# A change to a kernel

A Trainium2 kernel in Tile for eight cores. Each change is traced through the code before it is run; then its result is given, and at the end why.

## The inputs

From the reference program:

~~~python
D_MODEL = 2048
BATCH = 1
SEQ = 512
DEPTH = 2
N_REC = (DEPTH + 1) // 2
N_ATT = DEPTH // 2
RG_WIDTH = 2048
RG_HEADS = 8
RG_BLOCK = RG_WIDTH // RG_HEADS
CONV_WIDTH = 4
RG_C = 8.0
HG_HEADS = 16
HG_DK = 128
HG_DV = 128
HG_QK = HG_HEADS * HG_DK
HG_WIDTH = HG_HEADS * HG_DV
HG_CHUNK = 64
REC_IN = 2 * RG_WIDTH + 2 * HG_QK + 2 * HG_WIDTH
REC_OUT = RG_WIDTH + HG_WIDTH
REC_SPLITS = (RG_WIDTH, 2 * RG_WIDTH, 2 * RG_WIDTH + HG_QK,
              2 * RG_WIDTH + 2 * HG_QK, 2 * RG_WIDTH + 2 * HG_QK + HG_WIDTH)
ATT_HEADS = 8
ATT_DH = 128
ATT_QK = ATT_HEADS * 2 * ATT_DH
ATT_WIDTH = ATT_HEADS * 2 * ATT_DH
ATT_IN = 2 * ATT_QK + 2 * ATT_WIDTH
ATT_SPLITS = (ATT_QK, 2 * ATT_QK, 2 * ATT_QK + ATT_WIDTH)
ATT_BLOCK = 128
ROPE_DIM = ATT_DH // 4
ROPE_THETA = 500000.0
NORM_EPS = 1e-6
SUBLN_EPS = 1e-5
kernel_name = 'hybrid_rglru_hgrn2_diffattn'
_drawn_inputs = setup_float32
def setup_float32(seed: int = 0) -> dict:
    key = jax.random.key(0)
    ks = jax.random.split(key, 24)
    f32 = jnp.float32
    def nrm(k, shape, scale):
        return jax.random.normal(k, shape, f32) * scale
    u = jax.random.uniform(ks[10], (N_REC, RG_WIDTH), f32, 0.9, 0.999)
    a0 = u ** (1.0 / RG_C)
    rg_lambda = jnp.log(a0) - jnp.log1p(-a0)
    return {
        'x': nrm(ks[0], (BATCH, SEQ, D_MODEL), 1.0),
        'rec_norm': 1.0 + nrm(ks[1], (N_REC, D_MODEL), 0.01),
        'rec_w_in': nrm(ks[2], (N_REC, D_MODEL, REC_IN), D_MODEL ** -0.5),
        'rg_conv_w': nrm(ks[3], (N_REC, CONV_WIDTH, RG_WIDTH), CONV_WIDTH ** -0.5),
        'rg_conv_b': nrm(ks[4], (N_REC, RG_WIDTH), 0.01),
        'rg_w_gate_a': nrm(ks[5], (N_REC, RG_HEADS, RG_BLOCK, RG_BLOCK), RG_BLOCK ** -0.5),
        'rg_b_gate_a': nrm(ks[6], (N_REC, RG_WIDTH), 0.01),
        'rg_w_gate_x': nrm(ks[7], (N_REC, RG_HEADS, RG_BLOCK, RG_BLOCK), RG_BLOCK ** -0.5),
        'rg_b_gate_x': nrm(ks[8], (N_REC, RG_WIDTH), 0.01),
        'rg_lambda': rg_lambda,
        'hg_lb': nrm(ks[11], (N_REC, HG_QK), 0.5),
        'hg_out_norm': 1.0 + nrm(ks[12], (N_REC, HG_DV), 0.01),
        'rec_w_out': nrm(ks[13], (N_REC, REC_OUT, D_MODEL), REC_OUT ** -0.5),
        'att_norm': 1.0 + nrm(ks[14], (N_ATT, D_MODEL), 0.01),
        'att_w_in': nrm(ks[15], (N_ATT, D_MODEL, ATT_IN), D_MODEL ** -0.5),
        'att_q_norm': 1.0 + nrm(ks[16], (N_ATT, ATT_DH), 0.01),
        'att_k_norm': 1.0 + nrm(ks[17], (N_ATT, ATT_DH), 0.01),
        'att_lambda': nrm(ks[18], (N_ATT, 4, ATT_DH), 0.1),
        'att_sub_norm': 1.0 + nrm(ks[19], (N_ATT, 2 * ATT_DH), 0.01),
        'att_w_out': nrm(ks[20], (N_ATT, ATT_WIDTH, D_MODEL), ATT_WIDTH ** -0.5),
    }
def setup_float32(seed=0):
    import zlib
    import numpy as np
    out = dict(_drawn_inputs(seed))
    spreads = {}
    factors = {'rec_norm': 7.506,
     'rg_b_gate_a': 8.0,
     'rg_b_gate_x': 8.0,
     'hg_out_norm': 8.0,
     'att_norm': 8.0,
     'att_q_norm': 8.0,
     'att_k_norm': 8.0,
     'att_lambda': 2.699,
     'att_sub_norm': 8.0}
    for name, (base, spread) in spreads.items():
        noise = np.random.default_rng([zlib.crc32(name.encode()), seed]).standard_normal(out[name].shape)
        drawn = base * np.exp(spread * noise) if base else spread * noise
        out[name] = __import__('jax').numpy.asarray(drawn.astype(out[name].dtype))
    for name, factor in factors.items():
        out[name] = (out[name] * factor).astype(out[name].dtype)
    return out
def setup_inputs():
    return {k: jnp.asarray(v).astype(jnp.bfloat16) for k, v in setup_float32(0).items()}
~~~

## The kernel

This version passes the check below. Parts that the changes do not touch are left out, as marked.

~~~python
import math
import numpy as np
import concourse.bass as bass
from concourse.libnrt import PhysicalAddress, get_dma_mask_from_physical, logical_to_physical_core_id
from concourse import mybir
AF = mybir.ActivationFunctionType
OP = mybir.AluOpType
AX = mybir.AxisListType
BF = mybir.dt.bfloat16
F16 = mybir.dt.float16
F32 = mybir.dt.float32
U8 = mybir.dt.uint8
T = 512
D = 2048
GROUPS = [list(range(8))]
LAM_INIT = 0.8 - 0.6 * math.exp(-0.3)
HSCALE = 1.0 / 16.0
XSC = 64.0
def input_shard_spec():
    ax = ("core_a", "core_b", "hbm")
    return {
        "x": (None, ax, None),
        "rg_conv_w": (None, None, ax),
        "rg_conv_b": (None, ax),
        "rg_w_gate_a": (None, ax, None, None),
        "rg_b_gate_a": (None, ax),
        "rg_w_gate_x": (None, ax, None, None),
        "rg_b_gate_x": (None, ax),
        "rg_lambda": (None, ax),
        "rec_w_out": (None, None, ax),
        "att_norm": (None, ax),
        "att_w_out": (None, None, ax),
    }
def _level_masks():
    s = np.arange(128)[:, None]
    ms = []
    h = 1
    while h <= 32:
        n = np.arange(64)[None, :] // h
        ms.append((s // (2 * h) == n) & ((s // h) % 2 == 0))
        h *= 2
    return np.concatenate(ms, 1).astype(np.uint8)
def _rope_tables():
    half = 16
    inv = 500000.0 ** (-np.arange(0, 32, 2, dtype=np.float64) / 32)
    ang = np.arange(T, dtype=np.float64)[:, None] * inv
    cos, sin = np.cos(ang), np.sin(ang)
    cc = np.concatenate([cos, cos], 1)
    ss = np.concatenate([-sin, sin], 1)
    tab = np.stack([cc, ss], 1)
    tab = tab.reshape(4, 128, 2, 32).transpose(1, 0, 2, 3)
    return np.ascontiguousarray(tab).astype(np.float32).reshape(128, 256)
def kernel(tc, ins, outs):
# ... lines 54 to 56 left out
    V, S, G, PE, SY = nc.vector, nc.scalar, nc.gpsimd, nc.tensor, nc.sync
    out = outs[0]
    x = ins["x"]
    ET = mybir.EngineType
    bf = ml_dtypes.bfloat16
# ... lines 62 to 65 left out
    with contextlib.ExitStack() as es:
        cst = es.enter_context(tc.tile_pool(name="cst", bufs=1))
        wp = es.enter_context(tc.tile_pool(name="wp", bufs=1))
        psA = es.enter_context(tc.tile_pool(name="psA", bufs=4, space=bass.MemoryType.PSUM))
        psB = es.enter_context(tc.tile_pool(name="psB", bufs=4, space=bass.MemoryType.PSUM))
        l0 = es.enter_context(contextlib.ExitStack())
        w0 = l0.enter_context(tc.tile_pool(name="w0", bufs=1))
        def mm_ps():
            return psA.tile([128, 512], F32, name="mm", tag="mm")
        def aux_ps(dt=F32, n=512):
            return psB.tile([128, n], dt, name="aux", tag="aux")
        wz = cst.tile([128, 512], BF, name="wz")
        V.memset(wz[:], 0.0)
        ident = cst.tile([128, 128], BF, name="ident")
        prow = cst.tile([16, 128], BF, name="prow")
        prow2 = cst.tile([128, 128], BF, name="prow2")
        lamrow = cst.tile([2, 128], BF, name="lamrow")
        xs = w0.tile([128, D], BF, name="xs", tag="s4", bufs=6)
        pida = S.partition_id()
        SY.dma_start(out=xs[0:64, 0:512], in_=x[0, :, 0:512])
        SY.dma_start(out=prow[0:16, :], in_=ins["rec_norm"][0, :].rearrange("(k p) -> k p", p=128))
        SY.dma_start(out=xs[0:64, 512:D], in_=x[0, :, 512:D])
        ones_bf = cst.tile([128, 128], BF, name="ones_bf")
        V.memset(ones_bf[:], 1.0)
        V.memset(xs[64:128, :], 0.0)
        G.affine_select(out=ident[:], in_=ones_bf[:], pattern=[[-1, 128]], compare_op=OP.is_equal, fill=0.0, base=0, channel_multiplier=1)
        pid = SY.partition_id()
        w_in = ins["rec_w_in"]
        gw = {}
        def wload(name, gi, halves=1, w_t=None):
            if w_t is None:
                w_t = wp.tile([128, 16, 256], BF, name=f"w_{name}", tag="w8", bufs=6)
            v = w_in[0, :, bass.ds(pid * 256 + gi * 2048, 256)].rearrange("(k p) c -> p k c", p=128)
            n = 16 // halves
            for i in range(halves):
                SY.dma_start(out=w_t[:, i * n:(i + 1) * n, :], in_=v[:, i * n:(i + 1) * n, :])
            gw[name] = w_t
        w_f = wp.tile([128, 16, 256], BF, name="w_f", tag="w8", bufs=6)
        wf_v = w_in[0, :, bass.ds(pid * 256 + 3 * 2048, 256)].rearrange("(k p) c -> p k c", p=128)
        gw["f"] = w_f
        def wf_piece(i):
            SY.dma_start(out=w_f[:, 4 * i:4 * i + 4, :], in_=wf_v[:, 4 * i:4 * i + 4, :])
        S.dma_start(out=w_f[:, 0:4, :], in_=w_in[0, :, bass.ds(pida * 256 + 3 * 2048, 256)].rearrange("(k p) c -> p k c", p=128)[:, 0:4, :])
        SY.dma_start(out=w_f[:, 4:6, :], in_=wf_v[:, 4:6, :])
        SY.dma_start(out=lamrow[:], in_=ins["rg_lambda"][0, :].rearrange("(m p) -> m p", p=128))
        SY.dma_start(out=w_f[:, 6:8, :], in_=wf_v[:, 6:8, :])
        warmt = cst.tile([1, 1], F32, name="warmt")
        S.activation(warmt[:], ones_bf[0:1, 0:1], AF.Square)
        def vec_rows(r0, ap, n):
            SY.dma_start(out=prow2[r0:r0 + n, :], in_=ap)
        def load_rows():
            vec_rows(16, ins["rg_conv_w"][0, :, :].rearrange("t (m p) -> (t m) p", p=128), 8)
            vec_rows(24, ins["rg_conv_b"][0, :].rearrange("(m p) -> m p", p=128), 2)
            vec_rows(26, ins["rg_b_gate_a"][0, :].rearrange("(m p) -> m p", p=128), 2)
            vec_rows(28, ins["rg_b_gate_x"][0, :].rearrange("(m p) -> m p", p=128), 2)
            vec_rows(30, ins["hg_out_norm"][0:1, :], 1)
            vec_rows(31, ins["att_norm"][0, :].rearrange("(m p) -> m p", p=128), 2)
        NR = 33
        w_at = ins["att_w_in"]
        w_q = wp.tile([128, 16, 256], BF, name="w_q", tag="w8", bufs=6)
        wq_v = w_in[0, :, bass.ds(pid * 256 + 2 * 2048, 256)].rearrange("(k p) c -> p k c", p=128)
        identh = cst.tile([128, 128], F16, name="identh")
        V.tensor_copy(identh[:], ident[:])
        nhalf = cst.tile([128, 4], F32, name="nhalf")
        G.memset(nhalf[:], -0.5)
        def const_col(v, name):
            t_ = cst.tile([128, 1], F32, name=name)
            V.memset(t_[:], v)
            return t_
        splr = cst.tile([128, 128], BF, name="splr")
        V.memset(splr[:], 0.0)
        dg = cst.tile([128, 64], F16, name="dg")
# ... lines 138 to 143 left out
        def warm(n, w=512):
            for _ in range(n):
                wps = mm_ps()
                PE.matmul(wps[:, 0:w], lhsT=wz[:, 0:128], rhs=wz[:, 0:w], start=True, stop=True)
        class Coll:
            def __init__(self, dsts, extra=0, **kw):
                self.st = contextlib.ExitStack()
                self.cc = self.st.enter_context(tc.collective(replica_groups=GROUPS, shared_outs=list(dsts), sems=len(dsts) + extra, **kw))
                self.dsts = list(dsts)
                self.i = 0
            def send(self, src, pat="R p f -> S p R f", i=None, **kw):
                i = self.i if i is None else i
                d, s = self.dsts[i], self.cc.sems[i]
                if pat is None:
                    inc = self.cc.remote_dma_broadcast_einops(d, src, remote_sem=s, rearrange="R p (S f) -> S p R f")
                else:
                    inc = self.cc.remote_dma_broadcast_einops(d, src, remote_sem=s, repeat=pat, **kw)
                self.cc.wait_inc(s, inc, acquire=[d])
                self.i += 1
            def close(self):
                self.st.close()
        hTq = [wp.tile([128, 4096], F16, name=f"hT{i}", tag="h8", bufs=2) for i in range(2)]
        hTd = [w0.tile([128, 8, 512], F16, name=f"hTd{i}") for i in range(2)]
        xo = w0.tile([128, 8, 128], BF, name="xo")
        xt = w0.tile([128, 16, 64], BF, name="xt")
        xog = w0.tile([128, 2, 8, 64], F16, name="xog")
        rsb = w0.tile([128, 8, 64], F16, name="rsb")
        XC = [(2 * c, 2 * c + 2) for c in range(8)]
        NXC = len(XC)
        def hTc(c):
            k0, k1 = XC[c]
            return hTq[k0 // 8][:, (k0 % 8) * 512:((k1 - 1) % 8 + 1) * 512].rearrange("p (r k t) -> p r k t", r=8, t=64)
        cx = Coll([hTc(c).rearrange("p r k t -> p r (k t)") for c in range(NXC)] + [rsb[:], xo[:]])
        def hT(k):
            for c, (k0, k1) in enumerate(XC):
                if k0 <= k < k1:
                    return hTc(c)[:, :, k - k0, :]
        warm(4)
        warm(2, 128)
        grec = cst.tile([128, 16], F32, name="grec")
        ss = cst.tile([64, 3], F32, name="ss")
        rstd = cst.tile([64, 1], F32, name="rstd")
        sq1 = w0.tile([64, 1024], BF, name="sq1", tag="mx", bufs=4)
        sq2 = w0.tile([64, 1024], BF, name="sq2", tag="mx", bufs=4)
        hs = w0.tile([128, 16, 64], F16, name="hs")
        tps = []
        def xT(c):
            k0, k1 = XC[c]
            tp = aux_ps(F32, 256)
            for k in range(k0, k1):
                PE.matmul(tp[:, (k - k0) * 64:(k - k0) * 64 + 64], lhsT=xs[:, k * 128:(k + 1) * 128], rhs=ident[:, 0:64], start=True, stop=True)
            tps.append(tp)
        def xsend(c):
            k0, k1 = XC[c]
            n = k1 - k0
            V.tensor_tensor(hs[:, k0:k1, :], tps[c][:, 0:n * 64].rearrange("p (q t) -> p q t", q=n), grec[:, k0:k1].unsqueeze(2).to_broadcast([128, n, 64]), OP.mult)
            cx.send(hs[:, k0:k1, :].rearrange("p k t -> p (k t)"))
        def xcopy(c):
            k0, k1 = XC[c]
            V.tensor_copy(xt[:, k0:k1, :], tps[c][:, 0:(k1 - k0) * 64].rearrange("p (q t) -> p q t", t=64))
        def wf_gate(i, k):
            S.activation(w_f[0:1, i, 0:1], hs[0:1, k, 0:1], AF.Copy)
            SY.dma_start(out=w_f[:, i:i + 2, :], in_=wf_v[:, i:i + 2, :])
        xT(0)
        xT(1)
        p_ps = aux_ps(BF, 128)
# ... lines 210 to 221 left out
        S.activation(sq2[:, 0:576], xs[0:64, 1024:1600], AF.Square, accum_out=ss[:, 1:2])
        S.activation(w_f[0:1, 10, 0:1], hs[0:1, 7, 0:1], AF.Copy)
        for k in (10, 12, 14):
            SY.dma_start(out=w_f[:, k:k + 2, :], in_=wf_v[:, k:k + 2, :])
        S.activation(sq2[:, 576:1024], xs[0:64, 1600:2048], AF.Square, accum_out=ss[:, 2:3])
        warm(2)
        warm(1, 256)
        def f_chunk(c):
            k0, k1 = XC[c]
            for m in range(2):
                for k in range(k0, k1):
                    PE.matmul(f_ps[m][:].rearrange("p (r t) -> p r t", r=8), lhsT=gw["f"][:, k, m * 128:(m + 1) * 128], rhs=hT(k), start=(k == 0), stop=(k == 15))
        f_ps = [mm_ps() for _ in range(2)]
        f_chunk(0)
        ms = cst.tile([64, 1], F32, name="ms")
# ... lines 237 to 256 left out
        rsl = cst.tile([128, 64], F16, name="rsl")
        def proj_cm(name, m, mid=None):
            ps = mm_ps()
            for k in range(16):
                if k == 8 and mid is not None:
                    mid()
                if name in ("f", "q"):
                    PE.matmul(ps[:].rearrange("p (r t) -> p r t", r=8), lhsT=gw[name][:, k, m * 128:(m + 1) * 128], rhs=hT(k), start=(k == 0), stop=(k == 15))
                else:
                    PE.matmul(ps[:], lhsT=gw[name][:, k, m * 128:(m + 1) * 128], rhs=hTd[k // 8][:, k % 8, :], start=(k == 0), stop=(k == 15))
            return ps
        def big(name, dt=F32):
            return w0.tile([128, 1024], dt, name=name, tag="s4", bufs=6)
        def half(m):
            return slice(m * 512, (m + 1) * 512)
        for c in range(1, NXC):
            f_chunk(c)
            if c == 4:
                rp = aux_ps(F32, 64)
                PE.matmul(rp[:, 0:64], lhsT=ones_bf[:], rhs=dg[:], start=True, stop=True)
                V.tensor_copy(rsl[:], rp[:, 0:64])
                cx.send(rsl[:])
                S.activation(w_q[0:1, 4, 0:1], rsl[0:1, 0:1], AF.Copy)
        Sall = w0.tile([128, 5248], F16, name="Sall")
        G.memset(prow2[:], 0.0)
        for i in range(1, 4):
            SY.dma_start(out=w_q[:, 4 * i:4 * i + 4, :], in_=wq_v[:, 4 * i:4 * i + 4, :])
        gw["q"] = w_q
        lvlm = cst.tile([128, 6, 64], U8, name="lvlm")
        load_rows()
        SY.dma_start(out=lvlm[:], in_=c_lvl[:, :].rearrange("p (a b) -> p a b", a=6))
        wload("x", 0)
        wga = cst.tile([128, 2, 256], BF, name="wga")
        wgx = cst.tile([128, 2, 256], BF, name="wgx")
        SY.dma_start(out=wga[:], in_=ins["rg_w_gate_a"][0, 0, :, :].rearrange("(k p) c -> p k c", p=128))
        SY.dma_start(out=wgx[:], in_=ins["rg_w_gate_x"][0, 0, :, :].rearrange("(k p) c -> p k c", p=128))
        wload("rg", 1)
        wload("hg", 5)
        wload("v", 4)
        wo = wp.tile([128, 32, 256], BF, name="wo")
        SY.dma_start(out=wo[:, 0:16, :], in_=ins["rec_w_out"][0, 0:2048, :].rearrange("(k p) c -> p k c", p=128))
        SY.dma_start(out=wo[:, 16:32, :], in_=ins["rec_w_out"][0, 2048:4096, :].rearrange("(k p) c -> p k c", p=128))
        maskb_t = cst.tile([128, 512], BF, name="maskb_t")
        SY.dma_start(out=maskb_t[:], in_=c_maskb[:, :])
        rope = cst.tile([128, 4, 2, 32], F32, name="rope")
        SY.dma_start(out=rope[:], in_=c_rope[:, :].rearrange("p (a b c) -> p a b c", a=4, b=2))
        gqk = cst.tile([128, 2, 128], BF, name="gqk")
        for i, nm in enumerate(("att_q_norm", "att_k_norm")):
            SY.dma_start(out=gqk[:, i, :], in_=ins[nm][0, :].partition_broadcast(128))
        gsub = cst.tile([128, 256], BF, name="gsub")
        SY.dma_start(out=gsub[:], in_=ins["att_sub_norm"][0, :].partition_broadcast(128))
        alam = cst.tile([128, 4, 128], BF, name="alam")
        SY.dma_start(out=alam[:], in_=ins["att_lambda"][0, :, :].rearrange("a b -> (a b)").partition_broadcast(128).rearrange("p (a b) -> p a b", a=4))
        awo = wp.tile([128, 16, 256], BF, name="awo")
        SY.dma_start(out=awo[:], in_=ins["att_w_out"][0, :, :].rearrange("(k p) c -> p k c", p=128))
        Tt = big("Tt")
        KG = big("KG")
        rsf = rsb[:].rearrange("p r t -> p (r t)")
        def rscale(ps):
            t_ = w0.tile([128, 512], F32, name="cacc", tag="cacc", bufs=2)
            V.tensor_tensor(t_[:], ps[:], rsf, OP.mult)
            return t_
        def hdense(c):
            k0, k1 = XC[c]
            V.tensor_tensor(hTd[k0 // 8][:, k0 % 8:(k1 - 1) % 8 + 1, :].rearrange("p k (r t) -> p k r t", r=8), hTc(c).rearrange("p r k t -> p k r t"), rsb[:].unsqueeze(1).to_broadcast([128, k1 - k0, 8, 64]), OP.mult)
        for c in range(4):
            hdense(c)
# ... lines 324 to 329 left out
        sp4 = cst.tile([128, 2], F32, name="sp4")
        sp4n = cst.tile([128, 2], F32, name="sp4n")
        qs = big("qs")
        QF = big("QF")
        qk = w0.tile([128, 1024], BF, name="qk", tag="mx", bufs=4)
        q_ps = [mm_ps() for _ in range(2)]
        def q_mm(m, k0, k1):
            for k in range(k0, k1):
                PE.matmul(q_ps[m][:].rearrange("p (r t) -> p r t", r=8), lhsT=w_q[:, k, m * 128:(m + 1) * 128], rhs=hT(k), start=(k == 0), stop=(k == 15))
        q_mm(0, 0, 4)
        q_mm(1, 0, 4)
        for m in range(2):
            q_mm(m, 4, 16)
            ps = q_ps[m]
            if m == 0:
                p_ps3 = aux_ps(F32, 128)
                PE.matmul(p_ps3[:, 0:2], lhsT=splr[:], rhs=ident[:, 0:2], start=True, stop=True)
                V.tensor_scalar(sp4[:], p_ps3[:, 0:2], 4.0, None, OP.mult)
                V.tensor_scalar(sp4n[:], p_ps3[:, 0:2], -4.0, None, OP.mult)
# ... lines 349 to 352 left out
        p_ps2 = aux_ps(F32, 128)
        PE.matmul(p_ps2[:, 0:NR], lhsT=prow2[:], rhs=ident[:, 0:NR], start=True, stop=True)
        pc = cst.tile([128, NR], F32, name="pc")
        V.tensor_copy(pc[:], p_ps2[:, 0:NR])
        cw = lambda tap, m: pc[:, 16 + tap * 2 + m:17 + tap * 2 + m]
        cb = lambda m: pc[:, 24 + m:25 + m]
        hb = cst.tile([128, 4], F32, name="hb")
        V.tensor_scalar(hb[:], pc[:, 26:30], 0.5, None, OP.mult)
        gatt = cst.tile([128, 2], F32, name="gatt")
        V.tensor_scalar(gatt[:], pc[:, 31:33], HSCALE, None, OP.mult)
        cx.send(xt[:].rearrange("p k t -> p (k t)"), pat=None)
        cx.close()
        man.close()
        man.enter_context(tc.manual_schedule(engines={ET.PE, ET.Activation, ET.Pool, ET.SP}))
        es.enter_context(man)
        Sv1 = Sall[:, 128:5248].rearrange("p (b c) -> p b c", c=1280)
        Svb = Sall[:, 0:5120].rearrange("p (b c) -> p b c", c=640)
        dcol = w0.tile([128, 8], F32, name="dcol")
        def diag_level():
            dps = aux_ps(F32, 8)
            for b in range(8):
                PE.matmul(dps[:, b:b + 1], lhsT=qk[:, b * 128:b * 128 + 128], rhs=ones_bf[:, 0:1], start=True, stop=True)
            V.tensor_copy(dcol[:], dps[:])
        def diag_copy(b0, b1):
            for b in range(b0, b1):
                S.activation(Svb[:, b, 0:128], identh[:], AF.Copy, scale=dcol[:, b:b + 1])
        lv = {"T": Tt, "tn": 1024, "mx": None}
        def level_prep(h):
            n = 1024 // (2 * h)
            mx = w0.tile([128, 1024], BF, name="mxl", tag="mx", bufs=4)
            mv = mx[:].rearrange("p (n two h) -> p n two h", two=2, h=h)
            kv = KG[:].rearrange("p (n two h) -> p n two h", two=2, h=h)
            qv = QF[:].rearrange("p (n two h) -> p n two h", two=2, h=h)
            S.activation(mv[:, :, 0, :], kv[:, :, 0, :], AF.Copy)
            G.tensor_copy(mv[:, :, 1, :], qv[:, :, 1, :])
            if h < 256:
# ... lines 389 to 392 left out
                Tn = w0.tile([128, 512], F32, name="Tn", tag="Tn", bufs=2)
# ... lines 394 to 396 left out
        def level_mm(h, mx):
            if h <= 64:
# ... lines 399 to 401 left out
                for b in range(8):
                    PE.matmul(ps[:, b * 64:b * 64 + 64].rearrange("p (n h) -> p n h", h=h), lhsT=mx[:, b * 128:b * 128 + 128], rhs=mv[:, b * nb:(b + 1) * nb, 1, :], start=True, stop=True)
                if h == 64:
                    V.tensor_copy(Svb[0:64, :, 64:128], ps[0:64, :].rearrange("p (b c) -> p b c", c=64))
# ... lines 406 to 426 left out
        def level_step():
            if pend:
                level_mm(*pend.pop(0))
            if hs:
                h = hs.pop(0)
                pend.append((h, level_prep(h)))
        xc = [w0.tile([128, 512], F16, name=f"xc{m}") for m in range(2)]
        def conv(m, ps):
            cacc = w0.tile([128, 512], F32, name="cacc", tag="cacc", bufs=2)
            S.activation(cacc[:], ps[:], AF.Identity, scale=cw(3, m), bias=cb(m))
            for sft in (1, 2):
                V.scalar_tensor_tensor(cacc[:, sft:], ps[:, 0:512 - sft], cw(3 - sft, m), cacc[:, sft:], OP.mult, OP.add)
            V.tensor_copy(xc[m][:, 0:3], cacc[:, 0:3])
            V.scalar_tensor_tensor(xc[m][:, 3:], ps[:, 0:509], cw(0, m), cacc[:, 3:], OP.mult, OP.add)
        def first_levels():
            diag_level()
            for _ in range(2):
                h = hs.pop(0)
                pend.append((h, level_prep(h)))
            diag_copy(0, 8)
            level_mm(*pend.pop(0))
        kg1 = w0.tile([128, 512], BF, name="kg1", tag="mx", bufs=4)
# ... lines 449 to 451 left out
        ps = proj_cm("x", 0)
        conv(0, ps)
        ps = proj_cm("x", 1, mid=first_levels)
# ... lines 455 to 459 left out
        def gates(m):
            ps = mm_ps()
            for k in range(2):
                PE.matmul(ps[:], lhsT=wga[:, k, m * 128:(m + 1) * 128], rhs=xc[k][:], start=(k == 0), stop=(k == 1))
            S.activation(thr[:, half(m)], ps[:], AF.Tanh, scale=0.5, bias=hb[:, m:m + 1])
            ps = mm_ps()
            for k in range(2):
                PE.matmul(ps[:], lhsT=wgx[:, k, m * 128:(m + 1) * 128], rhs=xc[k][:], start=(k == 0), stop=(k == 1))
            S.activation(ix[:, half(m)], ps[:], AF.Tanh, scale=0.5, bias=hb[:, 2 + m:3 + m])
            S.activation(wt[:, half(m)], thr[:, half(m)], AF.Tanh, scale=sp4[:, m:m + 1], bias=sp4[:, m:m + 1])
            V.scalar_tensor_tensor(ix[:, half(m)], ix[:, half(m)], 1.0, xc[m][:], OP.add, OP.mult)
        YO = (2, 3, 0, 1)
        aw = {}
        def awload(name, gi, gate=None):
            w_t = wp.tile([128, 16, 256], BF, name=f"aw_{name}", tag="w8", bufs=6)
            if gate is not None:
                S.activation(w_t[0:1, 0, 0:1], gate, AF.Copy)
            src = w_at[0, :, bass.ds(pid * 256 + gi * 2048, 256)].rearrange("(k p) c -> p k c", p=128)
            for i in range(4):
                SY.dma_start(out=w_t[:, 4 * i:4 * i + 4, :], in_=src[:, 4 * i:4 * i + 4, :])
            aw[name] = w_t
        ya = [w0.tile([128, 512], F16, name=f"ya{m}") for m in range(2)]
        yb = [w0.tile([128, 512], F16, name=f"yb{m}") for m in range(2)]
        def recur(m):
            l1 = w0.tile([128, 512], F32, name="l1", tag="rgt", bufs=4)
            l2 = w0.tile([128, 512], F32, name="l2", tag="rgt", bufs=4)
            a_ = w0.tile([128, 512], F32, name="a_", tag="rgt", bufs=4)
            h_ = w0.tile([128, 512], F32, name="h_", tag="rgt", bufs=4)
# ... lines 488 to 496 left out
        sgr = [w0.tile([128, 512], F16, name=f"sgr{m}") for m in range(2)]
        sgh = [w0.tile([128, 512], F16, name=f"sgh{m}") for m in range(2)]
        ps = proj_cm("rg", 0, mid=level_step)
# ... lines 500 to 502 left out
        def mid_rg():
            level_step()
            gates(1)
        ps = proj_cm("rg", 1, mid=mid_rg)
# ... lines 507 to 509 left out
        yall = [wp.tile([128, 8, 512], F16, name=f"yall{i}", tag="w8", bufs=6) for i in range(4)]
# ... lines 511 to 522 left out
        vt = w0.tile([128, 2, 512], F16, name="vt")
        vps = {}
        def vproj(hd, j0, j1):
            if hd not in vps:
                vps[hd] = mm_ps()
            ps = vps[hd]
            for j in range(j0, j1):
                for k in range(16):
                    PE.matmul(ps[:, j * 128:j * 128 + 128], lhsT=hTd[k // 8][:, k % 8, j * 128:(j + 1) * 128], rhs=gw["v"][:, k, hd * 128:(hd + 1) * 128], start=(k == 0), stop=(k == 15))
            if j1 == 4:
                V.tensor_copy(vt[:, hd, :], ps[:])
        ops = [None, None]
        def av(hd):
            o_ps = mm_ps()
            for i in range(4):
                PE.matmul(o_ps[:, i * 128:512], lhsT=vt[:, hd, i * 128:(i + 1) * 128], rhs=Sall[:, hd * 2560 + i * 640:hd * 2560 + i * 512 + 512], start=(i == 0), stop=(i == 3))
            ops[hd] = o_ps
        def hgout(hd):
            o_ps = ops[hd]
            osq = w0.tile([128, 512], BF, name="osq", tag="osq", bufs=2)
            S.activation(osq[:], o_ps[:], AF.Square)
            ssp = aux_ps()
            PE.matmul(ssp[:], lhsT=ones_bf[:], rhs=osq[:], start=True, stop=True)
            rs = w0.tile([128, 512], F32, name="hrs", tag="hrs", bufs=2)
            S.activation(rs[:], ssp[:], AF.Ln, scale=1.0 / 128, bias=c_hgeps[:])
            S.activation(rs[:], rs[:], AF.Exp, scale=-0.5)
            V.tensor_tensor(rs[:], rs[:], sgh[hd][:], OP.mult)
            V.scalar_tensor_tensor(yb[hd][:], o_ps[:], pc[:, 30:31], rs[:], OP.mult, OP.mult)
            cy.send(yb[hd][:])
# ... lines 552 to 558 left out
        for m in range(2):
            V.tensor_scalar(xog[:, m], xo[:, :, m * 64:m * 64 + 64], gatt[:, m:m + 1], None, OP.mult)
        def oproj(pi, m, stop=False, r0=0, r1=8):
            for r in range(r0, r1):
                k = (16 if pi < 2 else 0) + 2 * r + (pi % 2)
                PE.matmul(xp[m][:], lhsT=wo[:, k, m * 128:(m + 1) * 128], rhs=yall[pi][:, r, :], start=(pi == YO[0] and r == 0), stop=(stop and r == 7), skip_group_check=True)
        h1u = [cst.tile([128, 512], F16, name=f"h1u{m}") for m in range(2)]
        x1b = [cst.tile([128, 512], BF, name=f"x1b{m}") for m in range(2)]
        x1q = [cst.tile([128, 512], BF, name=f"x1q{m}") for m in range(2)]
        h1a = [wp.tile([128, 8, 512], F16, name=f"h1a{i}", tag="h8", bufs=2) for i in range(2)]
        ssl = cst.tile([128, 4], F32, name="ssl")
        ss8 = cst.tile([128, 8, 4], F32, name="ss8")
        HC = (512, 256)
        def x1_post(m):
            for c0 in range(0, 512, HC[m]):
                V.scalar_tensor_tensor(h1u[m][:, c0:c0 + HC[m]], xp[m][:, c0:c0 + HC[m]], gatt[:, m:m + 1], xog[:, m].rearrange("p r t -> p (r t)")[:, c0:c0 + HC[m]], OP.mult, OP.add)
                ch.send(h1u[m][:, c0:c0 + HC[m]])
            V.tensor_tensor(x1b[m][:].rearrange("p (r t) -> p r t", t=64), xp[m][:].rearrange("p (r t) -> p r t", t=64), xo[:, :, m * 64:m * 64 + 64], OP.add)
            S.activation(x1q[m][:], x1b[m][:], AF.Square)
# ... lines 578 to 584 left out
        oproj(YO[1], 1, r1=4)
        oproj(YO[3], 0, stop=True)
        awload("k", 1, gate=yall[YO[3]][0:1, 0, 0:1])
        cy.close()
        ch = Coll([h1a[0][:], h1a[1][:, :, 0:256], h1a[1][:, :, 256:512], ss8[:]])
        x1_post(0)
        oproj(YO[1], 1, r0=4)
        oproj(YO[2], 1)
        oproj(YO[3], 1, stop=True)
        x1_post(1)
        l0.close()
        w1 = es.enter_context(tc.tile_pool(name="w1", bufs=1))
        man.close()
        man.enter_context(tc.manual_schedule(engines={ET.PE, ET.Activation, ET.Pool, ET.DVE, ET.SP}))
        qk_ps = {}
        def qkproj(i, j, r0=0, r1=8):
            if i == 0 and r0 == 0:
                qk_ps[j] = mm_ps()
            for r in range(r0, r1):
                k = 2 * r + i
                lh = h1a[i][:, r, j * 128:(j + 1) * 128]
                first, last = (i == 0 and r == 0), (i == 1 and r == 7)
                PE.matmul(qk_ps[j][:, 0:256], lhsT=lh, rhs=aw["q"][:, k, :], start=first, stop=last, skip_group_check=True)
                PE.matmul(qk_ps[j][:, 256:512], lhsT=lh, rhs=aw["k"][:, k, :], start=False, stop=last, skip_group_check=True)
        ms1 = w1.tile([128, 4], F32, name="ms1")
        epsq = w1.tile([128, 4], F32, name="epsq")
        rs16 = w1.tile([128, 4], F32, name="rs16")
        hrs = w1.tile([128, 4], F32, name="hrs1")
        def stats():
            V.reduce_sum(ms1[:], ss8[:].rearrange("p r f -> p f r"), axis=AX.X)
            V.tensor_scalar(ms1[:], ms1[:], 1.0 / D, 1e-6, OP.mult, OP.add)
            V.tensor_scalar(epsq[:], ms1[:], 1e-6 * HSCALE * HSCALE, None, OP.mult)
            G.tensor_tensor(rs16[:], ms1[:], nhalf[:], OP.pow)
        def stats2():
            V.tensor_scalar(rs16[:], rs16[:], 1.0 / HSCALE, None, OP.mult)
            V.tensor_scalar(hrs[:], rs16[:], 0.5, None, OP.mult)
        qkT = w1.tile([128, 4, 512], F16, name="qkT")
        qscale = 128 ** -0.5
        sqvt, r4t, qnt, att, attnT, yy, ot, rot, pt, lt, gpt, tht, gxt = ({} for _ in range(13))
        def sq(j):
            sqvt[j] = w1.tile([128, 512], F32, name="sqv", tag="sqv", bufs=2)
            S.activation(sqvt[j][:], qk_ps[j][:], AF.Square)
        def n1(j):
            r4 = r4t[j] = w1.tile([128, 4], F32, name="r4", tag="r4", bufs=2)
            V.reduce_sum(r4[:], sqvt[j][:].rearrange("p (a b) -> p a b", a=4), axis=AX.X)
            V.tensor_scalar(r4[:], r4[:], 1.0 / 128, epsq[:, j:j + 1], OP.mult, OP.add)
            S.activation(r4[:], r4[:], AF.Ln)
            S.activation(r4[:], r4[:], AF.Exp, scale=-0.5)
        def n2(j):
            r4 = r4t[j]
            qn = qnt[j] = w1.tile([128, 4, 128], F16, name="qn", tag="qn", bufs=2)
            for i in range(4):
                V.scalar_tensor_tensor(qn[:, i, :], qk_ps[j][:, i * 128:(i + 1) * 128], r4[:, i:i + 1], gqk[:, i // 2, :], OP.mult, OP.mult)
            rA = w1.tile([128, 4, 32], F32, name="rA", tag="rA", bufs=2)
            rB = w1.tile([128, 4, 32], F32, name="rB", tag="rB", bufs=2)
            ccb = rope[:, j, 0:1, :].to_broadcast([128, 4, 32])
            V.tensor_tensor(rA[:], qn[:, :, 0:32], ccb, OP.mult)
            V.tensor_tensor(rB[:, :, 0:16], qn[:, :, 16:32], rope[:, j, 1:2, 0:16].to_broadcast([128, 4, 16]), OP.mult)
            V.tensor_tensor(rB[:, :, 16:32], qn[:, :, 0:16], rope[:, j, 1:2, 16:32].to_broadcast([128, 4, 16]), OP.mult)
            V.tensor_tensor(qn[:, :, 0:32], rA[:], rB[:], OP.add)
        def qk_T(j):
            tp = aux_ps(F16, 512)
            for i in range(4):
                PE.transpose(tp[:, i * 128:(i + 1) * 128], qnt[j][:, i, :], identh[:])
            S.activation(qkT[:, :, j * 128:(j + 1) * 128], tp[:].rearrange("p (a b) -> p a b", a=4), AF.Copy)
        def scores(j):
            n = (j + 1) * 128
            pt[j], lt[j] = [], []
            for i in range(2):
                sc = aux_ps()
                PE.matmul(sc[:, 0:n], lhsT=qkT[:, i, j * 128:(j + 1) * 128], rhs=qkT[:, 2 + i, 0:n], start=True, stop=True)
                nm = w1.tile([128, 1], F32, name="nm", tag="nm", bufs=4)
                ns = w1.tile([128, 512], F32, name="ns", tag="ns", bufs=3)
                V.tensor_tensor_reduce(ns[:, 0:n], sc[:, 0:n], maskb_t[:, 512 - n:512], -qscale, 3.0e38, OP.add, OP.min, nm[:])
                p_ = w1.tile([128, 512], F16, name="p_", tag="p_", bufs=4)
                l_ = w1.tile([128, 1], F32, name="l_", tag="l_", bufs=4)
                S.activation(p_[:, 0:n], ns[:, 0:n], AF.Exp, scale=-1.0, bias=nm[:], accum_out=l_[:])
                pt[j].append(p_)
                lt[j].append(l_)
        def comb(j):
            n = (j + 1) * 128
            pr, lr = pt[j], lt[j]
            V.reciprocal(lr[0][:], lr[0][:])
            V.tensor_scalar(pr[0][:, 0:n], pr[0][:, 0:n], lr[0][:], None, OP.mult)
            V.reciprocal(lr[1][:], lr[1][:])
            V.tensor_tensor(lr[1][:], lr[1][:], nlam[:], OP.mult)
            at = att[j] = w1.tile([128, 512], F16, name="at", tag="at", bufs=2)
            V.scalar_tensor_tensor(at[:, 0:n], pr[1][:, 0:n], lr[1][:], pr[0][:, 0:n], OP.mult, OP.add)
        def at_T(j):
            n = (j + 1) * 128
            tp = aux_ps(F16, 512)
            for kb in range(j + 1):
                PE.transpose(tp[:, kb * 128:(kb + 1) * 128], att[j][:, kb * 128:(kb + 1) * 128], identh[:])
            aT = attnT[j] = w1.tile([128, 512], F16, name=f"aT{j}")
            S.activation(aT[:, 0:n], tp[:, 0:n], AF.Copy)
        va = w1.tile([128, 4, 256], F16, name="va")
        Gt = w1.tile([128, 4, 256], F16, name="Gt")
        def hproj(name, j):
            ps = mm_ps()[:, 0:256]
            for k2 in range(16):
                i, r = k2 // 8, k2 % 8
                PE.matmul(ps, lhsT=h1a[i][:, r, j * 128:(j + 1) * 128], rhs=aw[name][:, 2 * r + i, :], start=(k2 == 0), stop=(k2 == 15))
            return ps
        def vj(j):
            ps = hproj("v", j)
            S.activation(va[:, j, :], ps, AF.Copy, scale=rs16[:, j:j + 1])
        def gj(j):
            ps = gpt[j] = hproj("g", j)
            tht[j] = w1.tile([128, 256], F32, name="th", tag="th", bufs=2)
            S.activation(tht[j][:], ps, AF.Tanh, scale=hrs[:, j:j + 1])
        def gate(j):
            gx = w1.tile([128, 256], F32, name="gx", tag="gx", bufs=2)
            V.scalar_tensor_tensor(gx[:], gpt[j], hrs[:, j:j + 1], gsl[:], OP.mult, OP.mult)
            gxt[j] = gx
        def gate2(j):
            gx = gxt[j]
            V.scalar_tensor_tensor(Gt[:, j, :], tht[j][:], 1.0, gx[:], OP.add, OP.mult)
        y1a = [wp.tile([128, 2, 8, 256], F16, name=f"y1a{i}", tag="w8", bufs=6) for i in range(2)]
        def pv(j):
            o_ps = ot[j] = aux_ps(F32, 256)
            for kb in range(j + 1):
                PE.matmul(o_ps[:, 0:256], lhsT=attnT[j][:, kb * 128:(kb + 1) * 128], rhs=va[:, kb, :], start=(kb == 0), stop=(kb == j))
            osq = w1.tile([128, 256], F32, name="osq1", tag="osq1", bufs=2)
            so = w1.tile([128, 1], F32, name="so", tag="so", bufs=2)
            S.activation(osq[:], o_ps[:, 0:256], AF.Square, accum_out=so[:])
            V.tensor_scalar(so[:], so[:], 1.0 / 256, 1e-5, OP.mult, OP.add)
            ro = rot[j] = w1.tile([128, 1], F32, name="ro", tag="ro", bufs=2)
            G.tensor_tensor(ro[:], so[:], nhalf[:, 0:1], OP.pow)
        def yj(j):
            y_ = yy[j] = w1.tile([128, 256], F16, name="y_", tag="y_", bufs=2)
            V.scalar_tensor_tensor(y_[:], ot[j][:, 0:256], rot[j][:], Gt[:, j, :], OP.mult, OP.mult)
        yTl = []
        def y_T(j):
            tp = aux_ps(F16, 256)
            for m in range(2):
                PE.transpose(tp[:, m * 128:(m + 1) * 128], yy[j][:, m * 128:(m + 1) * 128], identh[:])
            yT = w1.tile([128, 256], F16, name="yT", tag="yT", bufs=4)
            V.tensor_copy(yT[:], tp[:, 0:256])
            if j < 3:
                cf.send(yT[:], i=j)
            else:
                for m in range(2):
                    cf.send(yT[:, m * 128:m * 128 + 128], i=(3, 9)[m], local_sem=cf.cc.sems[10 + m])
                yTl.append(yT)
        fos = {}
        def fproj(j, c0, c1, mid=None):
            ps = mm_ps()
            ms_ = [m for m in range(2) if c0 < (m + 1) * 128 and c1 > m * 128]
            for i, m in enumerate(ms_):
                PE.matmul(ps[:, i * 128:i * 128 + 128], lhsT=x1b[m][:, j * 128:(j + 1) * 128], rhs=ident[:], start=(i == 0), stop=False, skip_group_check=True)
            for i in range(16):
                if i == 12 and mid is not None:
                    mid()
                r, m = i % 8, i // 8
                k = 2 * r + m
                PE.matmul(ps[:, 0:c1 - c0], lhsT=y1a[j // 2][:, j % 2, r, m * 128:(m + 1) * 128], rhs=awo[:, k, c0:c1], start=False, stop=(i == 15), skip_group_check=True)
            return ps
        def final(j, mid=None):
            if j == 0:
                fo = w1.tile([128, 256], BF, name="fo", tag="fo", bufs=1)[:]
            else:
                fo = fin[j // 2][:, j % 2, 0, :]
            fos[j] = fo
            if j < 3:
                ps = fproj(j, 0, 256, mid)
                if j == 0:
                    V.tensor_copy(fo, ps[:, 0:256])
                else:
                    S.activation(fo, ps[:, 0:256], AF.Copy)
            else:
                for m in range(2):
                    ps = fproj(j, m * 128, m * 128 + 128)
                    V.tensor_copy(fo[:, m * 128:m * 128 + 128], ps[:, 0:128])
            if j == 0:
                cf.send(fo, i=4)
        def store(j):
            SY.dma_start(out=out[0, j * 128:(j + 1) * 128, :], in_=fin[j // 2][:, j % 2].rearrange("p r c -> p (r c)"))
        def to_rank0(own, early=False):
            for arm in tc.SwitchCoreId([ET.Pool, ET.SP]):
                base = arm.logical - arm.logical % 8
                phys = [logical_to_physical_core_id(base + r, arm.node_id_4) for r in range(8)]
                masks = [get_dma_mask_from_physical(p, phys[0]) for p in phys]
                r = arm.logical % 8
                assert phys[r] == arm.pa.phys, (phys, arm.pa)
                dst = PhysicalAddress.from_phys(phys[0])
                for n, j, c0, c1, last in own:
                    if r > 0:
                        cf.cc.remote_dma(fin[j // 2][:, j % 2, r, c0:c1], fos[j][:, c0:c1], remote_sem=cf.cc.sems[n], pid=dst.pnc, routing_id=dst.rid, dma_engine_mask=masks[r], local_sem=cf.cc.sems[12] if early else None)
                    else:
                        cf.cc.wait_inc(cf.cc.sems[n], sum(bin(m).count("1") for m in masks[1:]), acquire=[fd[n - 4]])
                        if last:
                            store(j)
                if r > 0 and not early:
                    cf.cc.wait_inc(cf.cc.sems[12], bin(masks[r]).count("1"), acquire_for_writing=[fos[1]], block_collective=True)
        qkproj(0, 0)
        qkproj(0, 1, 0, 2)
        st_ps = aux_ps(F32, 4)
        for j in range(4):
            for m in range(2):
                PE.matmul(st_ps[:, j:j + 1], lhsT=x1q[m][:, j * 128:(j + 1) * 128], rhs=ones_bf[:, 0:1], start=(m == 0), stop=(m == 1))
        V.tensor_copy(ssl[:], st_ps[:, 0:4])
        ch.send(ssl[:])
        nlam = cst.tile([128, 1], F32, name="nlam")
        lprod = cst.tile([128, 2, 128], F32, name="lprod")
        lsum = cst.tile([128, 2], F32, name="lsum")
# ... lines 790 to 795 left out
        gsl = cst.tile([128, 256], F32, name="gsl")
# ... lines 797 to 799 left out
        qkproj(1, 0)
        awload("v", 2, gate=h1a[1][0:1, 0, 0:1])
        awload("g", 3)
        sq(0)
# ... lines 804 to 818 left out
        qkproj(0, 3)
        qk_T(1)
        comb(0)
        n2(2)
        qkproj(1, 3)
        sq(3)
        fin = [wp.tile([128, 2, 8, 256], BF, name=f"fin{i}", tag="w8", bufs=6) for i in range(2)]
        fd = [fin[0][:, 0], fin[0][:, 1], fin[1][:, 0], fin[1][:, 1, :, 0:128], fin[1][:, 1, :, 128:256]]
        cf = Coll([y1a[j // 2][:, j % 2] for j in range(3)] + [y1a[1][:, 1, :, 0:128]] + fd + [y1a[1][:, 1, :, 128:256]], extra=3)
        at_T(0)
        scores(1)
        n1(3)
        vj(0)
        qk_T(2)
        comb(1)
# ... lines 834 to 866 left out
        gate(3)
        pv(3)
        gate2(3)
        yj(3)
        final(1)
        store(0)
        to_rank0([(5, 1, 0, 256, True)], early=True)
        y_T(3)
        final(2)
        final(3)
        man.close()
        to_rank0([(6, 2, 0, 256, True), (7, 3, 0, 128, False), (8, 3, 128, 256, True)])
        for m in range(2):
            cf.cc.wait_inc(cf.cc.sems[10 + m], nc.gpsimd.remote_dma_broadcast_local_sem_inc, acquire_for_writing=[yTl[0][:, m * 128:m * 128 + 128]], block_collective=True)
        cf.close()
~~~

## The check

Each version is built for the chip and then run in the instruction-level simulator with its race detector on. The run must end, and the outputs must be finite and agree with the reference within bounds. A version can fail by a data race, a semaphore race, a deadlock, NaN or inf, wrong values, a read of memory that it has not written, or a refusal by the build. The simulator fills memory that was never written with NaN and refuses most reads of bytes that still belong to an earlier tile. Tile gives a tile its slot at its first write; tiles of one tag take their slots in the order in which the code first writes them, while other ready work may be reordered; a deadlock over slots is found when the kernel is built.

## Change 1, to the kernel above

~~~diff
--- before.py
+++ after.py
@@ -27,9 +27,6 @@
         "rg_w_gate_x": (None, ax, None, None),
         "rg_b_gate_x": (None, ax),
         "rg_lambda": (None, ax),
-        "rec_w_out": (None, None, ax),
-        "att_norm": (None, ax),
-        "att_w_out": (None, None, ax),
     }
 def _level_masks():
     s = np.arange(128)[:, None]
@@ -119,7 +116,8 @@
             vec_rows(26, ins["rg_b_gate_a"][0, :].rearrange("(m p) -> m p", p=128), 2)
             vec_rows(28, ins["rg_b_gate_x"][0, :].rearrange("(m p) -> m p", p=128), 2)
             vec_rows(30, ins["hg_out_norm"][0:1, :], 1)
-            vec_rows(31, ins["att_norm"][0, :].rearrange("(m p) -> m p", p=128), 2)
+            for m in range(2):
+                vec_rows(31 + m, ins["att_norm"][0:1, bass.ds(pid * 128 + m * 1024, 128)], 1)
         NR = 33
         w_at = ins["att_w_in"]
         w_q = wp.tile([128, 16, 256], BF, name="w_q", tag="w8", bufs=6)
@@ -165,7 +163,7 @@
         hTq = [wp.tile([128, 4096], F16, name=f"hT{i}", tag="h8", bufs=2) for i in range(2)]
         hTd = [w0.tile([128, 8, 512], F16, name=f"hTd{i}") for i in range(2)]
         xo = w0.tile([128, 8, 128], BF, name="xo")
-        xt = w0.tile([128, 16, 64], BF, name="xt")
+        xt = w0.tile([128, 8, 2, 64], BF, name="xt")
         xog = w0.tile([128, 2, 8, 64], F16, name="xog")
         rsb = w0.tile([128, 8, 64], F16, name="rsb")
         XC = [(2 * c, 2 * c + 2) for c in range(8)]
@@ -200,7 +198,7 @@
             cx.send(hs[:, k0:k1, :].rearrange("p k t -> p (k t)"))
         def xcopy(c):
             k0, k1 = XC[c]
-            V.tensor_copy(xt[:, k0:k1, :], tps[c][:, 0:(k1 - k0) * 64].rearrange("p (q t) -> p q t", t=64))
+            V.tensor_copy(xt[:, k0 % 8:(k1 - 1) % 8 + 1, k0 // 8, :], tps[c][:, 0:(k1 - k0) * 64].rearrange("p (q t) -> p q t", t=64))
         def wf_gate(i, k):
             S.activation(w_f[0:1, i, 0:1], hs[0:1, k, 0:1], AF.Copy)
             SY.dma_start(out=w_f[:, i:i + 2, :], in_=wf_v[:, i:i + 2, :])
@@ -294,8 +292,9 @@
         wload("hg", 5)
         wload("v", 4)
         wo = wp.tile([128, 32, 256], BF, name="wo")
-        SY.dma_start(out=wo[:, 0:16, :], in_=ins["rec_w_out"][0, 0:2048, :].rearrange("(k p) c -> p k c", p=128))
-        SY.dma_start(out=wo[:, 16:32, :], in_=ins["rec_w_out"][0, 2048:4096, :].rearrange("(k p) c -> p k c", p=128))
+        for k in (0, 16):
+            for m in range(2):
+                SY.dma_start(out=wo[:, k:k + 16, m * 128:m * 128 + 128], in_=ins["rec_w_out"][0, k * 128:k * 128 + 2048, bass.ds(pid * 128 + m * 1024, 128)].rearrange("(k p) c -> p k c", p=128))
         maskb_t = cst.tile([128, 512], BF, name="maskb_t")
         SY.dma_start(out=maskb_t[:], in_=c_maskb[:, :])
         rope = cst.tile([128, 4, 2, 32], F32, name="rope")
@@ -308,7 +307,8 @@
         alam = cst.tile([128, 4, 128], BF, name="alam")
         SY.dma_start(out=alam[:], in_=ins["att_lambda"][0, :, :].rearrange("a b -> (a b)").partition_broadcast(128).rearrange("p (a b) -> p a b", a=4))
         awo = wp.tile([128, 16, 256], BF, name="awo")
-        SY.dma_start(out=awo[:], in_=ins["att_w_out"][0, :, :].rearrange("(k p) c -> p k c", p=128))
+        for m in range(2):
+            SY.dma_start(out=awo[:, :, m * 128:m * 128 + 128], in_=ins["att_w_out"][0, :, bass.ds(pid * 128 + m * 1024, 128)].rearrange("(k p) c -> p k c", p=128))
         Tt = big("Tt")
         KG = big("KG")
         rsf = rsb[:].rearrange("p r t -> p (r t)")
@@ -360,7 +360,7 @@
         V.tensor_scalar(hb[:], pc[:, 26:30], 0.5, None, OP.mult)
         gatt = cst.tile([128, 2], F32, name="gatt")
         V.tensor_scalar(gatt[:], pc[:, 31:33], HSCALE, None, OP.mult)
-        cx.send(xt[:].rearrange("p k t -> p (k t)"), pat=None)
+        cx.send(xt[:].rearrange("p s j t -> p (s j t)"), pat=None)
         cx.close()
         man.close()
         man.enter_context(tc.manual_schedule(engines={ET.PE, ET.Activation, ET.Pool, ET.SP}))
@@ -601,7 +601,7 @@
             if i == 0 and r0 == 0:
                 qk_ps[j] = mm_ps()
             for r in range(r0, r1):
-                k = 2 * r + i
+                k = 8 * i + r
                 lh = h1a[i][:, r, j * 128:(j + 1) * 128]
                 first, last = (i == 0 and r == 0), (i == 1 and r == 7)
                 PE.matmul(qk_ps[j][:, 0:256], lhsT=lh, rhs=aw["q"][:, k, :], start=first, stop=last, skip_group_check=True)
@@ -683,7 +683,7 @@
             ps = mm_ps()[:, 0:256]
             for k2 in range(16):
                 i, r = k2 // 8, k2 % 8
-                PE.matmul(ps, lhsT=h1a[i][:, r, j * 128:(j + 1) * 128], rhs=aw[name][:, 2 * r + i, :], start=(k2 == 0), stop=(k2 == 15))
+                PE.matmul(ps, lhsT=h1a[i][:, r, j * 128:(j + 1) * 128], rhs=aw[name][:, 8 * i + r, :], start=(k2 == 0), stop=(k2 == 15))
             return ps
         def vj(j):
             ps = hproj("v", j)
@@ -724,7 +724,7 @@
                 cf.send(yT[:], i=j)
             else:
                 for m in range(2):
-                    cf.send(yT[:, m * 128:m * 128 + 128], i=(3, 9)[m], local_sem=cf.cc.sems[10 + m])
+                    cf.send(yT[:, m * 128:m * 128 + 128], i=(3, 9)[m], local_sem=cf.cc.sems[11 + m])
                 yTl.append(yT)
         fos = {}
         def fproj(j, c0, c1, mid=None):
@@ -743,22 +743,23 @@
             if j == 0:
                 fo = w1.tile([128, 256], BF, name="fo", tag="fo", bufs=1)[:]
             else:
-                fo = fin[j // 2][:, j % 2, 0, :]
+                fo = fin[j // 2][:, j % 2, :, 0, :]
             fos[j] = fo
             if j < 3:
                 ps = fproj(j, 0, 256, mid)
                 if j == 0:
                     V.tensor_copy(fo, ps[:, 0:256])
                 else:
-                    S.activation(fo, ps[:, 0:256], AF.Copy)
+                    S.activation(fo, ps[:, 0:256].rearrange("p (m c) -> p m c", m=2), AF.Copy)
             else:
                 for m in range(2):
                     ps = fproj(j, m * 128, m * 128 + 128)
-                    V.tensor_copy(fo[:, m * 128:m * 128 + 128], ps[:, 0:128])
+                    V.tensor_copy(fo[:, m, :], ps[:, 0:128])
             if j == 0:
-                cf.send(fo, i=4)
-        def store(j):
-            SY.dma_start(out=out[0, j * 128:(j + 1) * 128, :], in_=fin[j // 2][:, j % 2].rearrange("p r c -> p (r c)"))
+                for m in range(2):
+                    cf.send(fo[:, m * 128:m * 128 + 128], i=(4, 10)[m])
+        def store(j, m0=0, m1=2):
+            SY.dma_start(out=out[0, j * 128:(j + 1) * 128, m0 * 1024:m1 * 1024], in_=fin[j // 2][:, j % 2, m0:m1].rearrange("p m r c -> p (m r c)"))
         def to_rank0(own, early=False):
             for arm in tc.SwitchCoreId([ET.Pool, ET.SP]):
                 base = arm.logical - arm.logical % 8
@@ -767,15 +768,14 @@
                 r = arm.logical % 8
                 assert phys[r] == arm.pa.phys, (phys, arm.pa)
                 dst = PhysicalAddress.from_phys(phys[0])
-                for n, j, c0, c1, last in own:
+                for n, j, m0, m1 in own:
                     if r > 0:
-                        cf.cc.remote_dma(fin[j // 2][:, j % 2, r, c0:c1], fos[j][:, c0:c1], remote_sem=cf.cc.sems[n], pid=dst.pnc, routing_id=dst.rid, dma_engine_mask=masks[r], local_sem=cf.cc.sems[12] if early else None)
+                        cf.cc.remote_dma(fin[j // 2][:, j % 2, m0:m1, r, :], fos[j][:, m0:m1, :], remote_sem=cf.cc.sems[n], pid=dst.pnc, routing_id=dst.rid, dma_engine_mask=masks[r], local_sem=cf.cc.sems[13] if early else None)
                     else:
                         cf.cc.wait_inc(cf.cc.sems[n], sum(bin(m).count("1") for m in masks[1:]), acquire=[fd[n - 4]])
-                        if last:
-                            store(j)
+                        store(j, m0, m1)
                 if r > 0 and not early:
-                    cf.cc.wait_inc(cf.cc.sems[12], bin(masks[r]).count("1"), acquire_for_writing=[fos[1]], block_collective=True)
+                    cf.cc.wait_inc(cf.cc.sems[13], bin(masks[r]).count("1"), acquire_for_writing=[fos[1]], block_collective=True)
         qkproj(0, 0)
         qkproj(0, 1, 0, 2)
         st_ps = aux_ps(F32, 4)
@@ -822,9 +822,9 @@
         n2(2)
         qkproj(1, 3)
         sq(3)
-        fin = [wp.tile([128, 2, 8, 256], BF, name=f"fin{i}", tag="w8", bufs=6) for i in range(2)]
-        fd = [fin[0][:, 0], fin[0][:, 1], fin[1][:, 0], fin[1][:, 1, :, 0:128], fin[1][:, 1, :, 128:256]]
-        cf = Coll([y1a[j // 2][:, j % 2] for j in range(3)] + [y1a[1][:, 1, :, 0:128]] + fd + [y1a[1][:, 1, :, 128:256]], extra=3)
+        fin = [wp.tile([128, 2, 2, 8, 128], BF, name=f"fin{i}", tag="w8", bufs=6) for i in range(2)]
+        fd = [fin[0][:, 0, 0], fin[0][:, 1], fin[1][:, 0], fin[1][:, 1, 0], fin[1][:, 1, 1]]
+        cf = Coll([y1a[j // 2][:, j % 2] for j in range(3)] + [y1a[1][:, 1, :, 0:128]] + fd + [y1a[1][:, 1, :, 128:256], fin[0][:, 0, 1]], extra=3)
         at_T(0)
         scores(1)
         n1(3)
@@ -870,12 +870,12 @@
         yj(3)
         final(1)
         store(0)
-        to_rank0([(5, 1, 0, 256, True)], early=True)
+        to_rank0([(5, 1, 0, 2)], early=True)
         y_T(3)
         final(2)
         final(3)
         man.close()
-        to_rank0([(6, 2, 0, 256, True), (7, 3, 0, 128, False), (8, 3, 128, 256, True)])
+        to_rank0([(6, 2, 0, 2), (7, 3, 0, 1), (8, 3, 1, 2)])
         for m in range(2):
-            cf.cc.wait_inc(cf.cc.sems[10 + m], nc.gpsimd.remote_dma_broadcast_local_sem_inc, acquire_for_writing=[yTl[0][:, m * 128:m * 128 + 128]], block_collective=True)
+            cf.cc.wait_inc(cf.cc.sems[11 + m], nc.gpsimd.remote_dma_broadcast_local_sem_inc, acquire_for_writing=[yTl[0][:, m * 128:m * 128 + 128]], block_collective=True)
         cf.close()
~~~

### Trace

1. The diff in order.
   - Spec: `rec_w_out`, `att_norm`, `att_w_out` become whole on each core.
   - `load_rows`: rows 31 and 32 of `prow2` from two slices at `pid * 128 + m * 1024`.
   - `xt`: `[128, 16, 64]` to `[128, 8, 2, 64]`, with `xcopy` and the last `cx.send`.
   - `wo`, `awo`: loads of 128 columns per `m`.
   - `qkproj`, `hproj`: weight chunk `2r + i` becomes `8i + r`.
   - `y_T`: local sems 10, 11 to 11, 12.
   - `final`, `store`, `to_rank0`: `fin` is `[128, 2, 2, 8, 128]`; j=0 is sent in two halves; local sem 12 to 13.
   - `cf`: eleven destinations, `extra=3`; callers changed to match.

2. Column ownership. Before, core `pid` held columns `256*pid` to `256*pid + 255`, which are chunks `2*pid` and `2*pid + 1`. Now m=0 gives columns `128*pid` on and m=1 gives `1024 + 128*pid` on, which are chunks `pid` and `8 + pid`. For core 7, m=1, the slice is 1920 to 2047, so it ends at the tensor's width of 2048. `pid` comes from `pid = SY.partition_id()`, set before `load_rows` is called, and each of these loads is issued on `SY`, so the register belongs to the issuing engine.

3. `prow2` rows. `vec_rows(31 + m, ..., 1)` writes `prow2[31:32]` and `prow2[32:33]` from `[1, 128]` slices. `NR = 33` and `gatt` reads `pc[:, 31:33]`, so column m holds the norm of chunk `8m + pid`. `G.memset(prow2[:], 0.0)` still stands ahead of `load_rows()`, as a dependency tracked on the same tile. Both rows are written under the same name before `p_ps2` reads them.

4. `wo` and `awo` coverage. Loop k=0, m=0 fills `wo[:, 0:16, 0:128]` from rows 0 to 2047; k=16, m=1 fills `wo[:, 16:32, 128:256]` from rows 2048 to 4095. The four pieces cover `[128, 32, 256]` without overlap. `awo` gets two pieces of `[128, 16, 128]`. Each `wo` DMA has 128 × 16 runs of 256 bytes, 128 runs per engine over 16 engines, far below the 65,535 that the Trainium skill's DMA page gives as the limit. Runs under 512 bytes cost speed; the destination runs are disjoint bytes.

5. `xt`. Can a chunk land in a wrong place or leave bytes unwritten? c=0: `xt[:, 0:2, 0, :]`, chunks 0 and 1. c=3: k0=6, `(8-1)%8+1 = 8`, so `xt[:, 6:8, 0, :]`. c=4: k0=8, `xt[:, 0:2, 1, :]`. c=7: `xt[:, 6:8, 1, :]`. Both sides have shape `[128, 2, 64]`. The eight calls would fill all 16 blocks exactly as before; the calls lie in lines left out, and the function's domain is unchanged. The send flattens `(s j t)`, and `"R p (S f) -> S p R f"` with f=128 gives destination S its chunks S (j=0) and 8+S (j=1). `xo[:, :, m * 64:m * 64 + 64]` therefore picks chunk `8m + pid`, matching `wo`'s column block m.

6. First-layer output. `oproj` contracts over recurrent channels, whose owner is still `pid * 256` through `w_in`, so its `2 * r + (pi % 2)` must stay, and it does. `xp[m]` holds chunk `8m + pid`; `gatt[:, m]`, `xog[:, m]` and `xo` for m agree. `h1u[m]` is broadcast into `h1a[m][:, R, t]`, hence `h1a[i][:, r]` is chunk `8i + r`. `qkproj` now uses `k = 8 * i + r` and `hproj` `8 * i + r`: i=0, r=0 is 0; i=0, r=7 is 7; i=1, r=7 is 15. `awload` leaves the chunk index in natural order. The statistics sum over all ranks and chunks, so order is irrelevant there.

7. `fproj`. Its `k = 2 * r + m` indexes `ATT_WIDTH` rows, owned as `pid * 256` through `att_w_in`; this is unchanged and right. The residual from `x1b[m]` goes to `ps[:, i*128...]`, chunk `8m + pid`, and `awo`'s column block m is the same chunk.

8. Semaphore numbers. The destination list is: 0 to 2 `y1a`, 3 the first half of `y1a[1][:, 1]`, 4 `fin[0][:, 0, 0]`, 5 `fin[0][:, 1]`, 6 `fin[1][:, 0]`, 7 and 8 `fin[1][:, 1, 0]` and `[:, 1, 1]`, 9 the second half of `y1a[1][:, 1]`, 10 `fin[0][:, 0, 1]`. That is 11, plus 3 extras: sems 0 to 13. Does an old local number now collide with destination 10? The sends use `sems[11 + m]`, the final waits use `sems[11 + m]`, and both uses of 12 in `to_rank0` are 13. Each number has one purpose.

9. j=0. `fo` is `[128, 256]`; halves of 128 go to `i=(4, 10)[m]`, whose destinations are `[128, 8, 128]`, fitting `"R p f -> S p R f"`. Both waits acquire their own half, so `store(0)`, which reads `fin[0][:, 0, 0:2]`, depends on both. Its column is `m*1024 + r*128 + c`, the true column. `fo` has one use of its single slot, so the second send cannot meet an overwrite.

10. j=1 to 3. `fo = fin[j // 2][:, j % 2, :, 0, :]` is `[128, 2, 128]`; the ScalarE copy reads `ps[:, 0:256]` as `[128, 2, 128]`, and the VectorE copies write `fo[:, m, :]` from `ps[:, 0:128]`. These are legal PSUM reads into SBUF. Rank r sends `fos[j][:, m0:m1, :]` into `fin[...][:, j % 2, m0:m1, r, :]`, equal shapes: `[128, 2, 128]` for n=5 and 6, `[128, 1, 128]` for n=7 and 8. Partition is dim 0 on both sides.

11. Rank 0's stores. Could an early store of j=3 read unlanded bytes? n=7 waits sem 7, acquires `fd[3] = fin[1][:, 1, 0]`, then `store(3, 0, 1)` reads just that half; n=8 pairs with `fd[4]` and `store(3, 1, 2)`. Slot r=0 is written by rank 0's own `V.tensor_copy`, a tracked write. Remote slots 1 to 7 and local slot 0 are disjoint bytes: for m=0 elements 0 to 127 are local, 128 to 1023 remote; for m=1 the same at 1024. Increment counts depend on masks, not shape, and stay one DMA per n.

12. Space. `xt` keeps 2048 bytes per partition and `fin` 8192; no tag gains a tile.

13. Weighing. No fault was found. The riskiest new access is the two-run `remote_dma` into `fin[...][:, j % 2, m0:m1, r, :]`; rank 0's `wait_inc(cf.cc.sems[n], ..., acquire=[fd[n - 4]])` covers it before `store(j, m0, m1)`. What remains is whether the builder takes that three-dimensional remote copy, on which the Trainium skill does not say. The forecast is a pass.

Verdict before the run: it passes the check (chance of passing: 87 in 100).

### Result

The version was refused by the build.

~~~text
AssertionError: expected contiguous dims after the partition dim: ap=[[4096, 128], [1024, 2], [1, 128]]
~~~

## Trying a fix

The message prints one access pattern: 128 partitions at row step 4096, then 2 runs at step 1024, each of 128 elements. A `fin` tile `[128, 2, 2, 8, 128]` has rows of 4096, and its `m` step is 8 × 128 = 1024. For n=5 and n=6, `m0:m1` is `0:2`, so destination `fin[j // 2][:, j % 2, m0:m1, r, :]` and source `fos[j][:, m0:m1, :]` both have this pattern; the message does not say which was tested. The new `fin` layout split a formerly contiguous run of 256. Step 13 left this open. A repair must give `remote_dma` one run per call, so it loops over `m`. Each call adds its own increments, so the waits on `sems[n]` and `sems[13]` must count them all. This keeps the contiguous stores.

~~~diff
--- before.py
+++ after.py
@@ -771,10 +771,11 @@
                 for n, j, m0, m1 in own:
                     if r > 0:
-                        cf.cc.remote_dma(fin[j // 2][:, j % 2, m0:m1, r, :], fos[j][:, m0:m1, :], remote_sem=cf.cc.sems[n], pid=dst.pnc, routing_id=dst.rid, dma_engine_mask=masks[r], local_sem=cf.cc.sems[13] if early else None)
+                        for m in range(m0, m1):
+                            cf.cc.remote_dma(fin[j // 2][:, j % 2, m, r, :], fos[j][:, m, :], remote_sem=cf.cc.sems[n], pid=dst.pnc, routing_id=dst.rid, dma_engine_mask=masks[r], local_sem=cf.cc.sems[13] if early else None)
                     else:
-                        cf.cc.wait_inc(cf.cc.sems[n], sum(bin(m).count("1") for m in masks[1:]), acquire=[fd[n - 4]])
+                        cf.cc.wait_inc(cf.cc.sems[n], (m1 - m0) * sum(bin(m).count("1") for m in masks[1:]), acquire=[fd[n - 4]])
                         store(j, m0, m1)
                 if r > 0 and not early:
-                    cf.cc.wait_inc(cf.cc.sems[13], bin(masks[r]).count("1"), acquire_for_writing=[fos[1]], block_collective=True)
+                    cf.cc.wait_inc(cf.cc.sems[13], 2 * bin(masks[r]).count("1"), acquire_for_writing=[fos[1]], block_collective=True)
         qkproj(0, 0)
         qkproj(0, 1, 0, 2)
~~~

Every `remote_dma` now moves one run of 128 elements per partition, the shape the kernel already used for j=3. Rank 0 waits for two copies per sender at n=5 and n=6 and for one at n=7 and n=8; `sems[13]` counts the two early copies. No tile or semaphore is added. The risk is a fault that the refusal hid, such as two copies sharing one semaphore, or another builder rule. A pass is likelier than not. Chance of passing: 82 in 100.

The patched version passed the check.

The run confirms that splitting the copies and raising the counts together get through the build and the check; the patched version was not run on a chip. No run tested the factors `(m1 - m0)` and `2 *` alone. The patch cures the fault for the check and gives up only the single copy per sender for n=5 and n=6. Another place to mend is `fin`: with c beside m again, and `store` permuting the columns, one copy would again be one run per partition; no run tried this.

## Why change 1 failed

The build's message gives the rule but names no call: the dimensions after the partition dimension must be contiguous. That it binds the operands of `remote_dma` is borne out by the patch, which changed only those operands and the counts that go with them, and passed. Equal shapes do not satisfy it. The early call for j=1 is the likely one refused, being first in code order.

Before the change, `fin[j // 2][:, j % 2, r, c0:c1]` met the rule because the columns lay next to each other for one `r`.

On a chip. The build refuses this version, so no program exists and nothing reaches a chip.

The trace in hindsight. Step 10 stopped short. It rightly noted "equal shapes" and "Partition is dim 0 on both sides", but left the strides unchecked, and the forecast of a pass in step 13 was false. Working out the step of m against the length of a run would have shown a gap of 896 elements. In the passing kernel every printed `remote_dma` operand was one run per partition. That was a warning in print, though not the rule itself.

Step 13 named this very copy as the open question, and the trace still gave 87. Its comfort, the `acquire` before `store(j, m0, m1)`, concerns ordering and has no bearing on whether the operand is legal.

The eleven destinations plus three extras and the chunks `8i + r` stay in the patched version. Step 11's "one DMA per n" held for the failing version; in the patched version n=5 and n=6 take two per sender.

To carry over. When a layout change touches a `remote_dma` operand, write out the step and count of each dimension, source and destination, and check that each partition still holds a single contiguous run. If the copy has to be split, recount every `wait_inc` on its remote and local semaphores.
